# A change to a kernel

A Trainium2 kernel in raw Bass. Each change is traced through the code before it is run; then its result is given, and at the end why.

## The inputs

From the reference program:

~~~python
D_MODEL = 1024
BATCH = 1
SEQ = 512
DEPTH = 1
FOURIER_GROUPS = 4
FOURIER_WIDTH = D_MODEL // 2
FOURIER_GROUP_DIM = FOURIER_WIDTH // FOURIER_GROUPS
MLA_HEADS = 8
QK_NOPE_DIM = 64
QK_ROPE_DIM = 32
V_HEAD_DIM = (D_MODEL // 2) // MLA_HEADS
Q_LORA_RANK = 384
KV_LORA_RANK = 256
Q_BLOCK = 128
ROPE_THETA = 10000.0
D_FF = 2816
NORM_EPS = 1e-6
N_ADA = 9
W_IN_COLS = FOURIER_WIDTH + Q_LORA_RANK + KV_LORA_RANK + QK_ROPE_DIM + 2 * D_MODEL
SPLIT_1 = FOURIER_WIDTH
SPLIT_2 = SPLIT_1 + Q_LORA_RANK
SPLIT_3 = SPLIT_2 + KV_LORA_RANK
SPLIT_4 = SPLIT_3 + QK_ROPE_DIM
HEAD_DIM = 64
NSA_HEADS = 8
NSA_KV = 2
DSA_HEADS = 8
IDX_HEADS = 4
IDX_DIM = 64
CMP_LEN = 32
CMP_STRIDE = 16
CMP_HIDDEN = 2 * HEAD_DIM
SLC_LEN = 64
SLC_TOPN = 16
WIN = 512
DSA_TOPK = 256
D_FF_2 = 4 * D_MODEL
D_MIX = (NSA_HEADS + DSA_HEADS) * HEAD_DIM
EPS = 1e-6
SLC_Q_BLOCK = 16
NEG = -1e30
NSA_COLS = [NSA_HEADS * HEAD_DIM] + [NSA_KV * HEAD_DIM] * 6 + [NSA_HEADS * 3]
D_IN = sum(IN_COLS)
def setup_inputs(seed=0):
    out = dict(first_inputs(seed))
    for name, value in second_inputs(seed + 1).items():
        if name != "x":
            out[name + "_2"] = value
    return out
def setup_inputs(seed=0):
    import zlib
    import numpy as np
    out = dict(_drawn_inputs(seed))
    spreads = {}
    factors = {'ada_b': 4.127,
     'ffn1_norm': 8.0,
     'mix_norm': 8.0,
     'q_norm': 8.0,
     'w_q_up': 8.0,
     'kv_norm': 8.0,
     'w_kv_up': 4.817,
     'w_mla_out': 4.517,
     'ffn2_norm': 8.0,
     'b_ada_2': 3.469,
     'g_pre_mix_2': 4.467,
     'g_post_mix_2': 8.0,
     'g_pre_ffn_2': 8.0,
     'g_post_ffn_2': 8.0,
     'cmp_pe_k_2': 8.0,
     'cmp_pe_v_2': 56.514,
     'cmp_w1_k_2': 3.105,
     'cmp_w2_k_2': 3.165}
    for name, (base, spread) in spreads.items():
        noise = np.random.default_rng([zlib.crc32(name.encode()), seed]).standard_normal(out[name].shape)
        drawn = base * np.exp(spread * noise) if base else spread * noise
        out[name] = __import__('jax').numpy.asarray(drawn.astype(out[name].dtype))
    for name, factor in factors.items():
        out[name] = (out[name] * factor).astype(out[name].dtype)
    return out
~~~

## The kernel

This version passes the check below. Parts that the changes do not touch are left out, as marked.

~~~python
from contextlib import ExitStack
import numpy as np
import concourse.bass as bass
from concourse import mybir
F32 = mybir.dt.float32
F32R = mybir.dt.float32r
I32 = mybir.dt.int32
ALU = mybir.AluOpType
ACT = mybir.ActivationFunctionType
AX = mybir.AxisListType.X
P = 128
D = 1024
T = 512
NC = D // P
NQ = T // P
HT = T // 2
# ... lines 17 to 20 left out
QK = NOPE + ROPE_1
NSA_HEADS, NSA_KV, HD = 8, 2, 64
# ... lines 23 to 30 left out
SLOT = 2048
# ... lines 32 to 34 left out
PT_SLOT = 3 * PT_ROW + 512
# ... lines 36 to 44 left out
FFN_TILES = 2 * sum(ITERS) + 16
W_FFN1 = 0
W_MIX = W_FFN1 + FFN_TILES
# ... lines 48 to 54 left out
W_OUT = W_MLA + 2
W_FFN2 = W_OUT + 4
# ... lines 57 to 67 left out
ADA_START = len(START_STEPS)
# ... lines 69 to 74 left out
V_PE = 256
A_FFN1, A_MIX, A_FFN2, A_PREMIX, A_POSTMIX, A_PREFFN, A_POSTFFN, A_G1, A_G3 = range(0, 72, 8)
X_INIT, X_F1A, X_F1B, X_MIX, X_F2A, X_F2B, X_FINAL, X_ATT, X_END = range(0, 72, 8)
# ... lines 78 to 105 left out
def build(nc, a, out):
    ctx = ExitStack()
    base = -(-nc.sbuf_base // 512) * 512
    used = [base]
    def place(name, shape, dt=F32, at=None):
        n = 4 * int(np.prod(shape[1:]))
        if at is None:
            at = used[0]
            used[0] += -(-n // 32) * 32
        return nc.alloc_sbuf_tensor_at(name, shape, dt, offset=at)
    def sem(name):
        return ctx.enter_context(nc.semaphore(name))
    raw = place("raw", [P, 2, SLOT])
    w_hi = place("w_hi", [P, 2, SLOT], F32R)
    w_lo = place("w_lo", [P, 2, SLOT], F32R)
    xT = place("xT", [P, NC, T])
    h_hi = place("h_hi", [P, NC, T], F32R)
    h_lo = place("h_lo", [P, NC, T], F32R)
    tt = place("tt", [P, 2, T])
    sq = place("sq", [P, 2, T])
    rb = place("rb", [P, T])
    sq_sum = place("sq_sum", [P, T])
    std = place("std", [P, T])
    ones = place("ones", [P, P])
    kst = place("kst", [P, K_COLS])
    vec = place("vec", [P, 320])
    mod = place("mod", [P, 120])
    fac = place("fac", [P, 72])
    cT = place("cT", [P, 2, NC])
    xx = std[:, 2 * P:3 * P]
    warm = place("warm", [P, 1])
    tile_rows = vec[:, 121:122]
    x_sums = std[:, 3 * P:3 * P + NQ]
# ... lines 139 to 144 stand in the diff
    def at(kb):
        assert arena + kb * KB <= end, kb
        return int(arena + kb * KB)
# ... lines 148 to 151 left out
    g_hi = place("g_hi", [P, 16, T], F32R, at=at(0))
    g_lo = place("g_lo", [P, 16, T], F32R, at=at(32))
    sg = place("sg", [P, 2, T], at=at(64))
# ... lines 155 to 160 stand in the diff
    lat = place("lat", [P, 5, T], at=at(36))
    kr_raw = place("kr_raw", [QK, T], at=at(86))
    sq_sum2 = place("sq_sum2", [P, T], at=at(88))
# ... lines 164 to 227 left out
    ps = ctx.enter_context(nc.psum_tensor("ps", [P, 8, 512], F32))
    B_ADA, B_NORM, B_NORM2 = 4, 5, 6
# ... lines 230 to 232 left out
    ROWS_Q = P // NQ
    SCALED_BANKS = {1: (6, 7), 2: (6, 7), 3: (2, 3), 4: (4, 7)}
    def scaled(i, m):
        return ps[:, SCALED_BANKS[i][m % 2]] if i else tt[:, m % 2]
    def norm_bank(i):
        return B_NORM2 if i == 5 else B_NORM
# ... lines 239 to 241 left out
    raw_in = [sem("raw_in0"), sem("raw_in1")]
    hi_done = sem("hi_done")
    split_done = sem("split_done")
    tile_used = sem("tile_used")
# ... lines 246 to 253 left out
    x_ready, y_ready = sem("x_ready"), sem("y_ready")
    n_tr = sem("norm_turned")
    n_sq, n_acc, n_sum, n_std, n_inv, n_rb = (sem(f"norm_{s}") for s in ("sq", "acc", "sum", "std", "inv", "rb"))
    l_sq, l_acc, l_sum, l_std, l_inv, l_rb = (sem(f"lat_{s}") for s in ("sq", "acc", "sum", "std", "inv", "rb"))
    h_t, h_hi_done, h_lo_done = sem("h_t"), sem("h_hi_done"), sem("h_lo_done")
# ... lines 259 to 264 stand in the diff
    q_ev = sem("q_ev")
    win_mm, win_hi, win_free = sem("win_mm"), sem("win_hi"), sem("win_free")
    u_half, u_folded, u_low = sem("u_half"), sem("u_folded"), sem("u_low")
# ... lines 268 to 275 left out
        sem(s) for s in ("gate_mm", "gate_done", "yb_mm", "yb_read", "yb_sum", "yb_hi", "yb_lo"))
# ... lines 277 to 287 left out
    wo2_mm = sem("wo2_mm")
    ident = kst[:, K_ID:K_ID + P]
# ... lines 290 to 296 stand in the diff
        return ON_DVE * (i - 1 - (i > N_PREFFN)) + m + 1
    def last_added(i):
        return added(i - 1 if i == N_PREFFN else i, ON_DVE - 1)
# ... lines 300 to 304 left out
    def tile_plan():
# ... lines 306 to 330 left out
        def parts(*names):
            loads, c = [], 0
            for name, n in names:
                first = I2[name] if isinstance(name, str) else I2[name[0]] + name[1]
# ... lines 335 to 352 left out
    arrived = {}
    for n in range(N_TILES):
        loads_before[n % 2] += len(plan[n][0]) if n in plan else 1
        arrived[n] = 16 * loads_before[n % 2]
# ... lines 357 to 368 left out
    def slot(t, n, kc, cols):
        room = t[:, n % 2] if t is raw else split_room(n)[t is w_lo]
        return room[:, 0:kc * cols].rearrange("p (k c) -> p k c", c=cols)
# ... lines 372 to 375 left out
        for iters in ITERS:
# ... lines 377 to 380 left out
    def signal(ins, s, i, per, tiles=1):
        ins.then_inc(tile_used, tiles) if i % per == per - 1 else ins.then_inc(s, 1)
    def wait_product(eng, s, i, per, n0, tiles=1, before=0):
# ... lines 384 to 393 left out
    def wait_rot2(eng, i):
        if ROT2[i][1]:
            eng.wait_ge(tile_used, ROT2[i][0] + 1)
        else:
            eng.wait_ge(rp_mm, 4 + sum(1 - last for _, last in ROT2[:i + 1]))
    @block.sync
    def _(sp):
        sp.dma_start(kst[:, 0:P], a["kst"][:, 0:P]).then_inc(id_in, 16)
        x_rows = a["x"].rearrange("o (c p) d -> p (o c) d", p=P)
        for c in range(NQ):
            sp.dma_start(x_nat[:, c], x_rows[:, c]).then_inc(x_in[c], 16)
# ... lines 405 to 407 left out
        def load_ada(s):
            w, c = ada_rows(s)
            if s < ADA_START + 2:
                sp.wait_ge(row_summed, (1, 4)[s - ADA_START])
            else:
                sp.wait_ge(ada_summed, s - 1 - ROWS)
            sp.dma_start(ada[:, s % 2], w[:, :, c:c + 256]).then_inc(ada_in[s % 2], 16)
# ... lines 415 to 420 stand in the diff
            if not first:
                sp.wait_ge(split_done, n0 + 2 * i + u - 1)
            src = w[:, :, bass.ds((i + it0) * 256, 256)]
            sp.dma_start(slot(raw, n0 + u, NC, 256), src).then_inc(raw_in[(n0 + u) % 2], 16)
        def load_down(n0, w, k0, kc, j, u):
            n = n0 + 2 * j + u
            sp.wait_ge(split_done, n - 1)
            sp.dma_start(slot(raw, n, kc, 256), w[:, k0 + u * kc:k0 + u * kc + kc, 256 * j:256 * j + 256]).then_inc(raw_in[n % 2], 16)
        for i in range(2):
            halves, gate_w, up_w, down_w = ffn_tiles(i)
            for half, (n0, it0, iters) in enumerate(halves):
                i0 = 0
                s0 = (ADA_START, ADA_START + 16, 38, 50)[2 * i + half]
                if n0 == 0:
                    load_gu(0, 0, gate_w, 0, 0, first=True)
                    for q, s in enumerate(START_STEPS):
                        w, c = ada_rows(s)
                        if q == 7:
                            sp.wait_ge(row_summed, 1)
                        sp.dma_start(start_ada(q), w[:, :, c:c + 256]).then_inc(start_in[q], 16)
                        if q == 1:
                            load_gu(0, 0, up_w, 0, 1, first=True)
                    load_gu(0, 1, gate_w, 0, 0)
                    load_ada(s0)
                    load_ada(s0 + 1)
                    sp.dma_start(kst[:, P:K_COLS], a["kst"][:, P:K_COLS]).then_inc(kst_in, 16)
                    load_gu(0, 1, up_w, 0, 1)
# ... lines 448 to 454 stand in the diff
                        s = s0 + u
# ... lines 456 to 461 stand in the diff
                        load_down(n0 + 2 * iters, down_w, 2 * it0, kc, j, u)
                    if i == 0 and j % 2 == 0:
                        for u in range(2):
                            load_ada(s0 + 2 * iters + j + u)
            if i == 0:
                for n in range(W_MIX, W_FFN2):
                    load_tile(n)
            else:
                for n in range(W_IN2, W_FFN3):
                    load_tile(n)
                    if n == W_CMP[0]:
                        for j, name in enumerate(("cmp_w2_k_2", "cmp_w2_k_2", "cmp_w2_v_2")):
                            sp.wait_ge(split_done, n)
                            sp.dma_start(w2sb[:, j, :], a[name].rearrange("o p d -> p (o d)")).then_inc(w2_in, 16)
        up_w, down_w = w2d(a["w_up_2"]), w2d(a["w_down_2"])
        for half in range(2):
# ... lines 478 to 531 left out
    def turned(t):
        first = PT_SLOT * (2 * (t // 8 % 2) + t % 2)
# ... lines 534 to 541 left out
    def _(pool):
# ... lines 543 to 604 left out
        scaled = [0]
# ... lines 606 to 622 left out
        for half in range(2):
# ... lines 624 to 632 left out
    def _(pe):
# ... lines 634 to 637 left out
        def group(o, n, kc, cols, c0, m, xh, xl, k0=0, start=True, stop=True, middle=None):
            wh, wl = slot(w_hi, n, kc, cols), slot(w_lo, n, kc, cols)
# ... lines 640 to 645 left out
        def pair_of_groups(banks, n, h_ready, first_done=None, high_first=False, middle=None):
            wh, wl = slot(w_hi, n, NC, 256), slot(w_lo, n, NC, 256)
            for k in range(NC):
                if middle is not None and k == NC // 2:
                    middle()
                if high_first:
                    pe.wait_ge(h_hi_done, h_ready + k + 1)
                    for m in range(2):
                        c = slice(P * m, P * m + P)
                        pe.matmul(ps[:, banks[m]], wh[:, k, c], h_hi[:, k], start=k == 0, stop=False)
                        pe.matmul(ps[:, banks[m]], wl[:, k, c], h_hi[:, k], start=False, stop=False)
                pe.wait_ge(h_lo_done, h_ready + k + 1)
                for m in range(2):
                    c = slice(P * m, P * m + P)
                    if high_first:
                        last = pe.matmul(ps[:, banks[m]], wh[:, k, c], h_lo[:, k], start=False, stop=k == NC - 1)
                    else:
                        last = mm3(ps[:, banks[m]], wh[:, k, c], wl[:, k, c], h_hi[:, k], h_lo[:, k], k == 0, k == NC - 1)
                    if first_done is not None and k == NC - 1 and m == 0:
                        last.then_inc(first_done, 1)
            return last
# ... lines 667 to 680 left out
        def norm_sum(i):
            if i:
                pe.wait_ge(n_std, i)
            bank, plain = norm_bank(i), ones[:, 0:ROWS_Q]
            pe.wait_ge(n_acc, last_added(i))
            quarter_sums(bank, sq_sum2 if i == N_FINAL_PRE else sq_sum, plain, True, False)
            for m in range(ON_DVE, NC):
                if m == NC - 1 and i in IDLE_NORMS:
                    idle_products(4, 0)
                pe.wait_ge(n_sq, squared(i, m))
                weight = gain2[:, m:m + 1].broadcast_to([P, ROWS_Q]) if i == N_FINAL_PRE else plain
                last = quarter_sums(bank, sq[:, m % 2], weight, False, m == NC - 1)
            last.then_inc(n_sum, 1)
        def columns_spread(bank):
            for c in range(NQ):
                last = pe.matmul(ps[:, bank, P * c:P * c + P], rb[:, c:c + 1].broadcast_to([P, P]), ident,
                                 start=True, stop=True)
            return last
        def norm_turn(i):
            pe.wait_ge(n_std, i + 1)
            pe.transpose(ps[:, norm_bank(i), P:2 * P], std[:, 0:P], ident).then_inc(n_tr, 1)
        def norm_spread(i):
            if i == N_POSTMIX:
                pe.wait_ge(n_inv, i + 1)
                spread(norm_bank(i), rb[:, 0:P]).then_inc(n_rb, 1)
            else:
                if i in IDLE_NORMS:
                    idle_products(2, 0)
                norm_turn(i)
                if i in IDLE_NORMS:
                    idle_products(2, 0)
                pe.wait_ge(n_inv, i + 1)
                columns_spread(norm_bank(i)).then_inc(n_rb, 1)
                if i in IDLE_NORMS:
                    idle_products(7, 0)
        def final_sum():
            quarter_sums(B_NORM2, sq_sum, ones[:, 0:ROWS_Q], True, False)
            for m in range(ON_DVE, NC):
                last = quarter_sums(B_NORM2, sq[:, m % 2], ones[:, 0:ROWS_Q], False, m == NC - 1)
            last.then_inc(f_sum, 1)
# ... lines 721 to 726 stand in the diff
                pe.wait_ge(ada_rows_ev, i + (s - ADA_START) // 2)
            for q in range(NQ):
                last = pe.matmul(ps[ROWS_Q * q:ROWS_Q * q + ROWS_Q, B_ADA, 0:P], ones[:, 0:ROWS_Q],
                                 ada_sum[:, q // 2, P * (q % 2):P * (q % 2) + P], start=True, stop=True)
            last.then_inc(ada_mm, 2)
        pe.wait_ge(id_in, 16)
        for i in range(2 * NQ):
# ... lines 734 to 736 left out
            if i >= 4:
                pe.wait_ge(x_ready, X_INIT + i - 3)
# ... lines 739 to 776 left out
        def first_products(u, k):
            wh, wl = slot(w_hi, u, NC, 256), slot(w_lo, u, NC, 256)
# ... lines 779 to 813 left out
        def gate_up(i, half, it):
            f = ffn[i]
            n0, it0, iters = ffn_tiles(i)[0][half]
            x0 = ((X_F1A, X_F1B), (X_F2A, X_F2B))[i][half]
            s0 = (ADA_START, ADA_START + 16, 38, 50)[2 * i + half]
            for u in range(2):
                pe.wait_ge(split_done, it * 2 + (n0 + u + 1))
# ... lines 821 to 827 stand in the diff
            halves = ffn_tiles(i)[0]
            for half, (n0, it0, iters) in enumerate(halves):
                s0 = (ADA_START, ADA_START + 16, 38, 50)[2 * i + half]
                x0 = ((X_F1A, X_F1B), (X_F2A, X_F2B))[i][half]
                first = i == 0 and half == 0
                if first:
                    pe.wait_ge(split_done, 3)
                    pe.wait_ge(f["silu"], 2 + START)
                    pair_of_groups((0, 1), 2, 0).then_inc(tile_used, 1)
                    pe.wait_ge(mod_read, 4)
                    ada_pair(s0)
                    pe.wait_ge(split_done, 4)
                    pe.wait_ge(f["hid"], 2 + START)
                    pair_of_groups((2, 3), 3, 0).then_inc(tile_used, 1)
                    pe.wait_ge(split_done, 5)
                    pe.wait_ge(f["silu"], 4 + START)
                    pair_of_groups((0, 1), 4, 0, middle=lambda: ada_pair(s0 + 2)).then_inc(tile_used, 1)
                    pe.wait_ge(split_done, 6)
# ... lines 846 to 852 stand in the diff
                with pe.Fori(0, 2) as jj:
                    for jo in range(2):
                        pe.wait_ge(x_ready, jj * 4 + (x0 + 2 * jo - 2))
                        for u in range(2):
                            if i == 0 and jo == 1 and u == 1:
                                ada_pair(s0 + 2 * iters, jj)
                            n = n1 + 2 * jo + u
                            pe.wait_ge(split_done, jj * 4 + (n + 1))
                            pe.wait_ge(f["hid"], 2 * it0 + iters * (u + 1) + START)
                            for m in range(2):
                                last = group(ps[:, 2 * jo + m], n, iters, 256, P * m, P, g_hi, g_lo,
                                             k0=iters * u, start=u == 0, stop=u == 1)
                                if u == 1 and m == 0:
# ... lines 866 to 873 stand in the diff
            return group(ps[0:m, g % 4], n, kc, cols, c0, m, xh, xl)
        g = 0
        for j, outs in enumerate((((0, P), (P, P)), ((0, P), (P, P)), ((0, P), (64, QK)), ((0, P), (P, P)), ((0, P), (P, P)))):
# ... lines 877 to 884 stand in the diff
                    for i, (b, s) in enumerate(((B_NORM, sq_sum), (B_NORM2, sq_sum2))):
                        pe.wait_ge(l_acc, (3, 5)[i])
                        quarter_sums(b, s, ones[:, 0:ROWS_Q], True, True).then_inc(l_sum, 1)
                if g == 9:
                    pe.wait_ge(l_inv, 1)
                    spread(B_NORM, rb[:, 2 * P:3 * P])
                    spread(B_NORM2, rb[:, 3 * P:4 * P]).then_inc(l_rb, 1)
# ... lines 892 to 895 left out
        pe.wait_ge(split_done, n + 1)
        ch, cl = slot(w_hi, n, 1, 256)[:, 0], slot(w_lo, n, 1, 256)[:, 0]
        def along_d(gr):
            pe.wait_ge(win_free, g + gr - 3)
# ... lines 900 to 924 left out
        for j in range(2):
            n = W_FO + j
            pe.wait_ge(split_done, n + 1)
            wh, wl = slot(w_hi, n, 4, 512), slot(w_lo, n, 4, 512)
# ... lines 929 to 1034 left out
        for i in range(8):
            n = W_MLA + i // 4
            if i % 4 == 0:
                pe.wait_ge(split_done, n + 1)
            pe.wait_ge(gate_done, 13 + i) if i < 4 else pe.wait_ge(yb_read, i - 3)
            signal(group(ps[:, i % 4], n, 4, 512, P * (i % 4), P, o_hi, o_lo), yb_mm, i, 4)
        pe.wait_ge(split_done, W_OUT + 1)
        pe.wait_ge(yb_read, 6)
        wh, wl = slot(w_hi, W_OUT, NC, 256), slot(w_lo, W_OUT, NC, 256)
        for k in range(NC):
            pe.wait_ge(yb_lo, k + 1)
            for i in range(2):
                c = slice(P * i, P * i + P)
                last = mm3(ps[:, i], wh[:, k, c], wl[:, k, c], h_hi[:, k], h_lo[:, k], k == 0, k == NC - 1)
                if k == NC - 1:
                    signal(last, wo_mm, i, 2)
        for i in range(2, 8):
            n = W_OUT + i // 2
            if i % 2 == 0:
# ... lines 1054 to 1061 stand in the diff
        norm_spread(N_FINAL_PRE)
        r = [0]
        def proj(n, half, middle=None):
            i = ROT1 + r[0]
            if r[0] == 2:
                pe.wait_ge(n_std, N_FINAL_PRE + 1)
# ... lines 1068 to 1073 left out
        def next_tile(n):
            pe.wait_ge(split_done, n + 1)
# ... lines 1076 to 1078 left out
        signal(pair_of_groups((1, 0), n, 24, rp_mm, high_first=True), rp_mm, 1, 2)
# ... lines 1080 to 1124 left out
        def compress(j):
# ... lines 1126 to 1128 left out
            wh, wl = slot(w_hi, n, 16, P), slot(w_lo, n, 16, P)
# ... lines 1130 to 1236 left out
        plain = ones[:, 0:ROWS_Q]
# ... lines 1238 to 1257 left out
        def four_groups(n, h_ready):
            def products(k, u):
                wh, wl = slot(w_hi, n + u, NC, 256), slot(w_lo, n + u, NC, 256)
# ... lines 1261 to 1279 left out
        for half in range(2):
# ... lines 1281 to 1333 left out
    def norm_squares(act, i, ready, first, src, chunks=range(NC)):
        for m in chunks:
            act.wait_ge(ready, first + m + 1)
            if m >= 2:
                act.wait_ge(n_acc, added(i, m - 2))
            elif i > 1:
                act.wait_ge(n_acc, last_added(i - 1))
            act.activation(sq[:, m % 2], src[:, m], ACT.Square).then_inc(n_sq, 1)
    def norm_root(act, i):
        act.wait_ge(n_sum, i + 1)
        if i:
# ... lines 1345 to 1353 stand in the diff
        def rows(v, lo, n, r, c=0):
            src = v.rearrange("o (m p) -> (o m) p", p=P) if len(v.shape) == 2 else v.rearrange("(m p) -> m p", p=P)
# ... lines 1356 to 1368 left out
        act.activation(cT[:, 0, :], cT[:, 0, :], ACT.Silu).then_inc(c_ready, 1)
# ... lines 1370 to 1376 left out
        act.activation(std[:, 0:NQ], x_sums, ACT.Sqrt, scale=1.0 / D, bias=eps[:, 0:1]).then_inc(n_std, 1)
        for pair in range(4):
# ... lines 1379 to 1381 left out
            act.copy(ada_sum[:], ps[:, 7].rearrange("p (a b) -> p a b", a=2)).then_inc(row_ready, 1)
            mod_high(act, 0, 0, chunks=(2 * pair, 2 * pair + 1))
        def ada_columns(s, i=0):
            act.wait_ge(ada_mm, i * 2 + (s + 2))
            act.wait_ge(mod_in, i * (16 * NQ) + (MOD_START + 8 * NQ * (s - ADA_START)))
            act.copy(ada_rows, ps[:, B_ADA, 0:P]).then_inc(ada_rows_ev, 1)
            act.wait_ge(ada_rows_ev, i + ((s - ADA_START) // 2 + 1))
            for q in range(NQ):
                c = 2 * s + q
                dst = mod[:, c:c + 1] if isinstance(i, int) else mod[:, bass.ds(i * 4 + c, 1)]
                act.dma_start(dst, ada_rows[ROWS_Q * q:ROWS_Q * q + 1, :]).then_inc(mod_in, 16)
        def run_ffn(i):
# ... lines 1394 to 1400 stand in the diff
                        act.activation(sg[:, m], ps[:, m], ACT.Silu).then_inc(f["silu"], 1)
                    ada_columns(s0, it)
                if i == 0 and half == 0:
                    for v in range(2):
                        ada_columns(s0 + 2 * iters + 2 * v)
# ... lines 1406 to 1414 stand in the diff
                root_table(act)
# ... lines 1416 to 1421 stand in the diff
            act.wait_ge(l_acc, j - 1) if j >= 2 else act.wait_ge(n_sum, 2)
            act.activation(sq[:, j % 2], lat[:, j], ACT.Square).then_inc(l_sq, 1)
        def fold_high(j):
            wait_product(act, win_mm, 6 + j, 2, W_MIX)
            act.copy(upper_u[:, j % 2], ps[:, (6 + j) % 4, HT:T]).then_inc(u_half, 1)
            act.wait_ge(u_folded, 2 * j + 2)
            act.wait_ge(win_free, 7 + j)
            act.copy(u_hi[:, j], tt[:, j % 2]).then_inc(win_hi, 1)
        def along_d_high(j):
            wait_product(act, win_mm, j, 4, W_DFT_D, before=5)
            act.copy(a_hi[:, j], ps[:, (10 + j) % 4]).then_inc(win_hi, 1)
        def along_s_high(j):
            wait_product(act, win_mm, j, 4, W_DFT_S, before=8)
            act.copy(u_hi[:, j], ps[:, (14 + j) % 4]).then_inc(win_hi, 1)
        def latent_high(j):
            act.wait_ge(l_t, j + 1)
            act.copy(ln_hi[:, j], tt[:, j % 2]).then_inc(l_hi_done, 1)
# ... lines 1439 to 1492 left out
        def exps(t):
# ... lines 1494 to 1496 left out
            act.activation(p1[:, (t + 3) % P1_SLOTS], ps[:, B_S[t % len(B_S)]], ACT.Exp, bias=small1[:, 8 + t % 8:9 + t % 8],
                           scale=QK ** -0.5, accum_out=small1[:, 16 + t % 16:17 + t % 16]).then_inc(at_exp, 1)
# ... lines 1499 to 1503 left out
        def out_high(pair):
            act.wait_ge(at_pv, 4 * pair + 4)
            act.copy(o_hi[:, pair], ps[:, B_O[pair % 2]]).then_inc(o_hi_done, 1)
# ... lines 1507 to 1510 left out
        act.wait_ge(tile_used, W_QUP + 2)
# ... lines 1512 to 1521 left out
            act.activation(gate[:, i], ps[:, i % 4], ACT.Sigmoid).then_inc(gate_done, 1)
        for i in range(8):
# ... lines 1524 to 1531 stand in the diff
        norm_root(act, N_FINAL_PRE)
        act.wait_ge(f_sum, 1)
        act.activation(std[:, P:2 * P], ps[:, B_NORM2, 0:P], ACT.Sqrt, scale=1.0 / D, bias=eps[:, 0:1]).then_inc(f_std, 1)
        mod_high(act, 3, 72)
        def raw_copy(i):
# ... lines 1537 to 1539 left out
            act.copy(rp_raw2[:, b], ps[:, raw_bank(i)]).then_inc(rp_raw, 1)
            for lo in (0, HD):
                first, second = slice(lo, lo + 32), slice(lo + 32, lo + HD)
# ... lines 1543 to 1548 left out
        act.copy(sq_sum[:], ps[:, B_NORM2]).then_inc(f_kept, 1)
# ... lines 1550 to 1574 left out
        def blocks_high(j):
# ... lines 1576 to 1581 left out
            for rows, odd in ((lower, 0), (upper, 1)):
                first = V_PE + 32 * j + odd
# ... lines 1584 to 1650 left out
        for half in range(2):
# ... lines 1652 to 1665 left out
    def _(dve):
        count = [0]
        def step(ins):
            count[0] = count[0] + 1
            ins.then_inc(dve_step, 1)
            dve.wait_ge(dve_step, count[0])
        def column(t, c):
            return t[:, c:c + 1]
# ... lines 1674 to 1683 left out
        def norm_add(i, m):
            dve.wait_ge(n_sq, squared(i, m))
            src = sq[:, m % 2]
            if m == 0:
                if i:
                    dve.wait_ge(n_sum, i)
                if i > 1:
                    dve.wait_ge(n_acc, last_added(i - 1))
                if i == N_FINAL_PRE:
                    step(dve.tensor_scalar(sq_sum2[:], src, column(gain2, 0), None, ALU.mult))
                dve.tensor_copy(sq_sum[:], src).then_inc(n_acc, 1)
            else:
                dve.wait_ge(n_acc, added(i, m - 1))
                if i == N_FINAL_PRE:
                    step(dve.scalar_tensor_tensor(sq_sum2[:], src, column(gain2, m), sq_sum2[:], ALU.mult, ALU.add))
                dve.tensor_tensor(sq_sum[:], sq_sum[:], src, ALU.add).then_inc(n_acc, 1)
        def norm_inverse(i):
            if i == N_POSTMIX:
                dve.wait_ge(n_std, i + 1)
                dve.reciprocal(rb[:, 0:P], std[:, 0:P]).then_inc(n_inv, 1)
            else:
                dve.wait_ge(n_tr, i - (i > N_POSTMIX))
                dve.reciprocal(rb[:, 0:NQ], ps[:, norm_bank(i), P:2 * P:ROWS_Q]).then_inc(n_inv, 1)
        def norm_of(i):
            dve.wait_ge(n_rb, i + 1)
            return ps[:, norm_bank(i)]
        def chunks_then_add(i, chunk):
            for m in range(NC):
# ... lines 1712 to 1717 stand in the diff
                if m is not None:
                    if m >= 2:
                        dve.wait_ge(h_lo_done, 8 * i + m - 1)
                    dve.scalar_tensor_tensor(scaled(i, m), xT[:, m], column(fac, factor + m), inverse,
                                             ALU.mult, ALU.mult).then_inc(h_t, 1)
                if m != chunks[0]:
# ... lines 1724 to 1729 stand in the diff
            step(dve.tensor_scalar(running, w[:, 0], cT[:, c, 0:1], None, ALU.mult))
            for j in range(1, NC):
                ins = dve.scalar_tensor_tensor(dst if j == NC - 1 else running, w[:, j], cT[:, c, j:j + 1], running,
                                               ALU.mult, ALU.add)
                if j < NC - 1:
                    step(ins)
            ins.then_inc(ada_summed, 1)
        def ada_step(s, i=0, per=0):
            b = s % 2
            dve.wait_ge(ada_in[b], i * (8 * per) + 16 * ((s - ADA_START) // 2 + 1))
            dve.wait_ge(ada_mm, i * per + (s - 1))
            weighted_sum(ada_sum[:, b], ps[:, B_RUN, 256 * b:256 * b + 256], ada[:, b], 0 if s < ADA_1 else 1)
        def copy_x(m):
            dve.wait_ge(x_tr, m + 1)
            c, h = divmod(m, 2)
            dve.tensor_copy(xT[:, 4 * h:4 * h + 4, P * c:P * c + P],
                            ps[:, m % 4].rearrange("p (m t) -> p m t", t=P)).then_inc(x_ready, 1)
# ... lines 1747 to 1749 left out
        for lo, hi in ((0, 109), (128, 208), (256, 320)):
            ins = dve.tensor_copy(vec[:, lo:hi], ps[:, B_NORM2, lo:hi])
# ... lines 1752 to 1776 left out
        def add_product(bank, m, factor):
            dve.scalar_tensor_tensor(xT[:, m], ps[:, bank], column(fac, factor + m), xT[:, m],
                                     ALU.mult, ALU.add).then_inc(x_ready, 1)
        def block2_factors():
# ... lines 1781 to 1783 left out
            for dst, g, v in ((A_POSTMIX, 72 + 16, V_POSTMIX), (A_POSTFFN, 72 + 40, V_POSTFFN)):
                step(dve.tensor_tensor(fac[:, dst:dst + 8], mod[:, g:g + 8], vec[:, v:v + 8], ALU.mult))
            step(dve.tensor_tensor(fac[:, A_PREMIX:A_PREMIX + 8], fac[:, A_PREMIX:A_PREMIX + 8], vec[:, V_FINAL:V_FINAL + 8], ALU.mult))
        def run_ffn(i):
            f = ffn[i]
            for half, (n0, it0, iters) in enumerate(ffn_tiles(i)[0]):
# ... lines 1790 to 1799 stand in the diff
                        dve.wait_ge(f["silu"], it * 2 + (2 * it0 + m + 1 + START))
                        dve.wait_ge(tile_used, it * 2 + (n0 + 2))
                        k = 2 * it + m
                        dve.wait_ge(f["hid"], it * 2 + (2 * it0 + m + START))
                        step(dve.tensor_tensor(tt[:, m], sg[:, m], ps[:, 2 + m], ALU.mult))
# ... lines 1805 to 1810 stand in the diff
                    step(dve.tensor_scalar(fac[:, A_G1:A_G1 + 8], mod[:, 16:24], 0.5, None, ALU.mult))
# ... lines 1812 to 1818 stand in the diff
                            block2_factors()
                        if m == 2:
                            angles_turns(1, pos2[:])
# ... lines 1822 to 1825 left out
                    if i == 0 and m % 4 == 0:
                        for u in range(2):
                            ada_step(s0 + 2 * iters + m // 2 + u)
                    if m % 2:
                        dve.wait_ge(tile_used, n1 + 2 * (m // 2) + 2)
                    else:
                        dve.wait_ge(down_first, 4 * (2 * i + half) + m // 2 + 1)
                    add_product(m % 4, m, (A_G1, A_G3)[i])
                if half == 0:
# ... lines 1835 to 1842 stand in the diff
        norm_inverse(1)
        dve.wait_ge(ada_summed, ADA_STEPS_1 - ROWS)
        modulated(1, A_MIX, 24)
        read_mod(40, 72, V_ADA1 + 40, ADA_STEPS_1)
        read_mod(72, 2 * ADA_STEPS_1, V_ADA2, ADA_STEPS_1)
        gained(A_FFN2, 56, V_FFN2)
# ... lines 1849 to 1855 stand in the diff
            dve.wait_ge(l_sq, j + 1)
            s = sq_sum if j < 3 else sq_sum2
            if j in (0, 3):
                dve.wait_ge(n_sum, 2)
                dve.tensor_copy(s[:], sq[:, j % 2]).then_inc(l_acc, 1)
            else:
                dve.wait_ge(l_acc, j)
                dve.tensor_tensor(s[:], s[:], sq[:, j % 2], ALU.add).then_inc(l_acc, 1)
        def fold(j):
            f, u = tt[:, j % 2], ps[:, (6 + j) % 4]
            dve.wait_ge(u_half, j + 1)
            first, mirrored = u[:, 1:HT], upper_u[:, j % 2, HT - 1:0:-1]
            dve.tensor_tensor(f[:, 1:HT], first, mirrored, ALU.add).then_inc(u_folded, 1)
            dve.tensor_tensor(f[:, HT + 1:T], first, mirrored, ALU.subtract).then_inc(u_folded, 1)
            dve.tensor_copy(f[:, 0:T:HT], u[:, 0:T:HT]).then_inc(win_free, 1)
            dve.wait_ge(win_hi, j + 1)
            dve.tensor_tensor(u_lo[:, j], tt[:, j % 2], u_hi[:, j].bitcast(F32), ALU.subtract).then_inc(u_low, 1)
# ... lines 1873 to 2006 left out
        for m in range(NC + 1):
            if m < NC:
# ... lines 2009 to 2014 left out
                dve.tensor_tensor(tt[:, m % 2], gate[:, m], ya[:, m], ALU.add).then_inc(yb_sum, 1)
            if m >= 1:
# ... lines 2017 to 2019 left out
                dve.tensor_tensor(h_lo[:, k], tt[:, k % 2], h_hi[:, k].bitcast(F32), ALU.subtract).then_inc(yb_lo, 1)
        def mix_out(m):
# ... lines 2022 to 2028 stand in the diff
        norm_inverse(N_FINAL_PRE)
        modulated(3, A_PREMIX, 72)
# ... lines 2031 to 2043 left out
        def final_norm(m):
            dve.scalar_tensor_tensor(xT[:, m], xT[:, m], column(vec, V_FINAL + m), sq_sum[:],
                                     ALU.mult, ALU.mult).then_inc(x_ready, 1)
# ... lines 2047 to 2134 left out
        def cmp_scores(b):
# ... lines 2136 to 2138 left out
            for gr in range(2):
                ins = dve.tensor_tensor(s.rearrange("p (q g h n) -> p q g h n", q=2, g=2, n=32)[:, :, gr],
# ... lines 2141 to 2224 left out
        def add_normed(factor, first, inverse):
            def chunk(m):
                if m:
                    dve.wait_ge(x_ready, first + m)
                step(dve.scalar_tensor_tensor(tt[:, m % 2], y2[:, m], column(fac, factor + m), inverse, ALU.mult, ALU.mult))
                dve.tensor_tensor(xT[:, m], xT[:, m], tt[:, m % 2], ALU.add).then_inc(x_ready, 1)
# ... lines 2231 to 2268 left out
        for half in range(2):
# ... lines 2270 to 2284 left out
            def down(m):
# ... lines 2286 to 2326 left out
~~~

## The check

Each version is built for the chip and then run in the instruction-level simulator with its race detector on. The run must end, and the outputs must be finite and agree with the reference within bounds. A version can fail by a data race, a semaphore race, a deadlock, NaN or inf, wrong values, a read of memory that it has not written, or a refusal by the build. The simulator fills memory that was never written with NaN and refuses most reads of bytes that still belong to an earlier tile. The race detector takes semaphore waits and drains, with what follows from them, as order. Queue order serves between TensorE's matmuls and transposes, except in the row-tile case below; on another engine it does not order a compute instruction's write after an earlier compute instruction's read, whatever the distance. It also counts as data races, when nothing orders them, two engines on one PSUM bank and 32-partition quadrant, reads included; two matmuls from different row tiles of one tiling mode into one bank and quadrant; and two Pool instructions in which different Q7 cores both read or both write the same 16 partitions, the cores being counted from each operand's start partition. A wait on an engine's compute instruction covers its earlier compute instructions. Most reads of SBUF or PSUM bytes last written under another tensor's name are refused, padding included.

## Change 1, to the kernel above

~~~diff
--- before.py
+++ after.py
@@ -139,6 +139,8 @@
     ada_rows = rb[:, 2 * P:3 * P]
     eps, free, tiny = vec[:, 110:112], vec[:, 112:120], vec[:, 120:121]
     gain2, postmix2 = vec[:, 208:216], vec[:, 216:224]
+    shift_out = {1: vec[:, 224:226], 2: vec[:, 226:228]}
+    shift_sum = tt[:, 0, 0:256]
     arena = -(-used[0] // 512) * 512
     end = nc.sbuf_usable_end
     KB = 1024
@@ -155,6 +157,8 @@
     ada = place("ada", [P, 2, NC, 256], at=at(68))
     ada_sum = place("ada_sum", [P, 2, 256], at=at(84))
     ada_more = place("ada_more", [P, 5, NC, 256], at=at(24))
+    z_hi2 = place("z_hi2", [P, NC, T], F32R, at=at(0))
+    z_lo2 = place("z_lo2", [P, NC, T], F32R, at=at(48))
     ya = place("ya", [P, NC, T], at=at(0))
     ln_hi = place("ln_hi", [P, 5, T], F32R, at=at(16))
     ln_lo = place("ln_lo", [P, 5, T], F32R, at=at(26))
@@ -259,6 +263,8 @@
     xf_done, ff_done, cross_sum = (sem(f"second_{s}") for s in ("xf", "ff", "sums"))
     f_sum, f_std, f_inv, f_rb, f_kept = (sem(f"final_{s}") for s in ("sum", "std", "inv", "rb", "kept"))
     down_first = sem("down_first")
+    z_hi_done, z_lo_done, z_used, z_scaled, z_kept = (sem(f"plain_{s}") for s in ("high", "low", "used", "scaled", "kept"))
+    shift_summed, shift_mm = sem("shift_summed"), sem("shift_mm")
     l_t, l_hi_done, l_lo_done = sem("l_t"), sem("l_hi_done"), sem("l_lo_done")
     ffn = [{s: sem(f"ffn{i}_{s}") for s in ("silu", "hid")} for i in (1, 2)]
     f3 = {s: sem(f"ffn3_{s}") for s in ("relu", "sq", "hid")}
@@ -290,7 +296,8 @@
     N_FINAL_PRE = 3
     N_POSTMIX, N_PREFFN = 4, 5
     ON_DVE = NC - 2
-    IDLE_NORMS = (1, 2, N_FINAL_PRE)
+    IDLE_NORMS = (N_FINAL_PRE,)
+    PLAIN = {1: (W_MIX, A_MIX, 24, h_hi, h_lo), 2: (W_FFN2, A_FFN2, 48, z_hi2, z_lo2)}
     def squared(i, m):
         return NC * (i - 1 - (i > N_PREFFN)) + m + 1
     def added(i, m):
@@ -415,6 +422,8 @@
         def load_tile(n):
             loads, kc, cols = plan[n]
             sp.wait_ge(split_done, n - 1)
+            if n == W_MIX + 2:
+                sp.wait_ge(shift_summed, 1)
             for src, c0, m, p0, k0 in loads:
                 sp.dma_start(slot(raw, n, kc, cols)[p0:p0 + src.shape[0], k0:k0 + src.shape[1], c0:c0 + m], src).then_inc(raw_in[n % 2], 16)
         def load_gu(n0, i, w, it0, u, first=False):
@@ -448,7 +457,7 @@
                     load_ada(s0 + 2)
                     load_ada(s0 + 3)
                     i0 = 2
-                with sp.Fori(i0, iters) as it:
+                def load_step(it):
                     for u, w in enumerate((gate_w, up_w)):
                         load_gu(n0, it, w, it0, u)
                     for u in range(2):
@@ -456,6 +465,12 @@
                         w, c = ada_rows(s)
                         sp.wait_ge(ada_summed, it * 2 + (s - 1 - ROWS))
                         sp.dma_start(ada[:, s % 2], w[:, :, bass.ds(it * 512 + c, 256)]).then_inc(ada_in[s % 2], 16)
+                if n0 == W_FFN2:
+                    load_step(0)
+                    sp.wait_ge(shift_summed, 2)
+                    i0 = 1
+                with sp.Fori(i0, iters) as it:
+                    load_step(it)
                 kc = iters
                 for j in range(4):
                     for u in range(2):
@@ -721,6 +736,37 @@
         def final_spread():
             pe.wait_ge(f_inv, 1)
             spread(B_NORM2, rb[:, P:2 * P]).then_inc(f_rb, 1)
+        def plain_tile(i, banks, first_done=None):
+            n, _, _, zh, zl = PLAIN[i]
+            wh, wl = slot(w_hi, n, NC, 256), slot(w_lo, n, NC, 256)
+            pe.wait_ge(x_ready, (X_F1B, X_MIX)[i - 1] + 6)
+            for k in range(NC):
+                if k == 2:
+                    pe.wait_ge(shift_summed, i)
+                    for m in range(2):
+                        last = pe.matmul(ps[:, B_NORM2, m:m + 1], shift_sum[:, P * m:P * m + P], ones[:, 0:1],
+                                         start=True, stop=True)
+                    last.then_inc(shift_mm, 1)
+                    norm_sum(i)
+                elif k == 3:
+                    norm_turn(i)
+                elif k == 4:
+                    pe.wait_ge(n_inv, i + 1)
+                    columns_spread(norm_bank(i)).then_inc(n_rb, 1)
+                pe.wait_ge(z_hi_done, 8 * (i - 1) + k + 1)
+                for m in range(2):
+                    c = slice(P * m, P * m + P)
+                    pe.matmul(ps[:, banks[m]], wh[:, k, c], zh[:, k], start=k == 0, stop=False)
+                    pe.matmul(ps[:, banks[m]], wl[:, k, c], zh[:, k], start=False, stop=False)
+                pe.wait_ge(z_lo_done, 8 * (i - 1) + k + 1)
+                for m in range(2):
+                    c = slice(P * m, P * m + P)
+                    last = pe.matmul(ps[:, banks[m]], wh[:, k, c], zl[:, k], start=False, stop=k == NC - 1)
+                    if k == NC - 1 and m == 0 and first_done is not None:
+                        last.then_inc(first_done, 1)
+                if i == 1 and k < NC - 1:
+                    last.then_inc(z_used, 1)
+            last.then_inc(tile_used, 1)
         def ada_pair(s, i=0):
             pe.wait_ge(ada_summed, i * 2 + (s + 2 - ROWS))
             if s > ADA_START or not isinstance(i, int):
@@ -821,7 +867,7 @@
                 pe.wait_ge((f["silu"], f["hid"])[u], it * 2 + (2 * it0 + START))
                 if half:
                     pe.wait_ge(x_ready, x0 - 2 + 2 * u)
-                pair_of_groups((2 * u, 2 * u + 1), n0 + u, (0, 16)[i], high_first=u == 0 and half == 0 and i == 1).then_inc(tile_used, 1)
+                pair_of_groups((2 * u, 2 * u + 1), n0 + u, (0, 16)[i]).then_inc(tile_used, 1)
             ada_pair(s0, it)
         def run_ffn(i):
             f = ffn[i]
@@ -846,7 +892,14 @@
                     pe.wait_ge(f["hid"], 4 + START)
                     pair_of_groups((2, 3), 5, 0).then_inc(tile_used, 1)
                     ada_pair(s0 + 4)
-                with pe.Fori(3 if first else 0, iters) as it:
+                plain = n0 == W_FFN2
+                if plain:
+                    pe.wait_ge(split_done, n0 + 1)
+                    plain_tile(2, (0, 1))
+                    pe.wait_ge(split_done, n0 + 2)
+                    pair_of_groups((2, 3), n0 + 1, 16, high_first=True).then_inc(tile_used, 1)
+                    ada_pair(s0)
+                with pe.Fori(3 if first else 1 if plain else 0, iters) as it:
                     gate_up(i, half, it)
                 pe.wait_ge(f["silu"], 2 * (it0 + iters) + START)
                 n1 = n0 + 2 * iters
@@ -866,8 +919,6 @@
                                     last.then_inc(down_first, 1)
                             last.then_inc(tile_used, 1)
         run_ffn(0)
-        norm_sum(1)
-        norm_spread(1)
         def win_group(g, n, kc, cols, c0, m, xh, xl):
             if g >= 4:
                 pe.wait_ge(win_free, g - 3)
@@ -877,8 +928,11 @@
             n = W_MIX + j
             pe.wait_ge(split_done, n + 1)
             if j == 0:
-                signal(pair_of_groups((0, 1), n, 8, win_mm, high_first=True), win_mm, 1, 2)
-                g = 2
+                plain_tile(1, (0, 1), win_mm)
+                continue
+            if j == 1:
+                signal(pair_of_groups((2, 3), n, 8, win_mm, high_first=True), win_mm, 3, 2)
+                g = 4
                 continue
             for c0, m in outs:
                 if g == 8:
@@ -1054,8 +1108,6 @@
                 pe.wait_ge(split_done, n + 1)
             pe.wait_ge(yb_read, 5 + i) if i < 4 else pe.wait_ge(x_ready, X_MIX + i - 3)
             signal(group(ps[:, i % 4], n, NC, 256, P * (i % 2), P, h_hi, h_lo), wo_mm, i, 2)
-        norm_sum(2)
-        norm_spread(2)
         run_ffn(1)
         norm_sum(N_FINAL_PRE)
         final_sum()
@@ -1345,9 +1397,21 @@
             act.wait_ge(n_rb, i)
         act.activation(std[:, 0:P], ms[:] if i == N_PREFFN else ps[:, norm_bank(i), 0:P], ACT.Sqrt, scale=1.0 / D,
                        bias=(tiny if i == N_FINAL_PRE else eps)[:, 0:1]).then_inc(n_std, 1)
+    def plain_high(act, i, ready, first, chunks=range(NC)):
+        _, factor, _, zh, _ = PLAIN[i]
+        for m in chunks:
+            act.wait_ge(ready, first + m + 1)
+            act.activation(zh[:, m], xT[:, m], ACT.Identity, scale=fac[:, factor + m:factor + m + 1]).then_inc(z_hi_done, 1)
+    def keep_inverse(act, i):
+        act.wait_ge(n_rb, i + 1)
+        act.copy(sq_sum[:], ps[:, norm_bank(i)]).then_inc(z_kept, 1)
+    def wait_plain_used(eng, m):
+        eng.wait_ge(z_used, m + 1) if m < NC - 1 else eng.wait_ge(tile_used, W_MIX + 1)
     def mod_high(act, i, shift, chunks=range(NC)):
         for m in chunks:
             act.wait_ge(h_t, 8 * i + m + 1)
+            if i == 1:
+                wait_plain_used(act, m)
             act.activation(h_hi[:, m], scaled(i, m), ACT.Identity, bias=mod[:, shift + m:shift + m + 1]).then_inc(h_hi_done, 1)
     @block.scalar
     def _(act):
@@ -1394,7 +1458,13 @@
             f = ffn[i]
             for half, (n0, it0, iters) in enumerate(ffn_tiles(i)[0]):
                 s0 = (ADA_START, ADA_START + 16, 38, 50)[2 * i + half]
-                with act.Fori(0, iters) as it:
+                plain = n0 == W_FFN2
+                if plain:
+                    for m in range(2):
+                        act.wait_ge(z_scaled, m + 1)
+                        act.activation(sg[:, m], ps[:, m], ACT.Silu, bias=shift_out[2][:, m:m + 1]).then_inc(f["silu"], 1)
+                    ada_columns(s0)
+                with act.Fori(1 if plain else 0, iters) as it:
                     for m in range(2):
                         act.wait_ge(tile_used, it * 2 + (n0 + 1))
                         act.wait_ge(f["hid"], it * 2 + (2 * it0 + START))
@@ -1406,9 +1476,11 @@
             if i == 0:
                 root_table(act)
                 for v in range(2):
-                    norm_squares(act, 1, x_ready, X_F1B, xT, chunks=range(4 * v, 4 * v + 2))
-                    ada_columns(s0 + 2 * iters + 2 * v)
-                    norm_squares(act, 1, x_ready, X_F1B, xT, chunks=range(4 * v + 2, 4 * v + 4))
+                    for m in range(4 * v, 4 * v + 4):
+                        if m % 4 == 2:
+                            ada_columns(s0 + 2 * iters + 2 * v)
+                        norm_squares(act, 1, x_ready, X_F1B, xT, chunks=(m,))
+                        plain_high(act, 1, x_ready, X_F1B, chunks=(m,))
             else:
                 norm_squares(act, 3, x_ready, X_F2B, xT, chunks=range(4))
                 sines(tab2, 1)
@@ -1416,6 +1488,7 @@
                 norm_squares(act, 3, x_ready, X_F2B, xT, chunks=range(4, NC))
         run_ffn(0)
         norm_root(act, 1)
+        keep_inverse(act, 1)
         mod_high(act, 1, 24)
         for j in range(5):
             act.wait_ge(win_free, j + 1)
@@ -1524,8 +1597,11 @@
             act.wait_ge(yb_sum, i + 1)
             act.copy(h_hi[:, i], tt[:, i % 2]).then_inc(yb_hi, 1)
         root_table(act)
-        norm_squares(act, 2, x_ready, X_MIX, xT)
+        for m in range(NC):
+            norm_squares(act, 2, x_ready, X_MIX, xT, chunks=(m,))
+            plain_high(act, 2, x_ready, X_MIX, chunks=(m,))
         norm_root(act, 2)
+        keep_inverse(act, 2)
         mod_high(act, 2, 48)
         act.dma_start(pos2[:], a["positions_2"].broadcast_to([P, T])).then_inc(pos_in, 16)
         run_ffn(1)
@@ -1712,6 +1788,36 @@
                 chunk(m)
                 if m < ON_DVE:
                     norm_add(i, m)
+        def plain_low(i, m):
+            _, factor, _, zh, zl = PLAIN[i]
+            dve.wait_ge(z_hi_done, 8 * (i - 1) + m + 1)
+            dve.scalar_tensor_tensor(zl[:, m], xT[:, m], column(fac, factor + m), zh[:, m].bitcast(F32),
+                                     ALU.mult, ALU.subtract).then_inc(z_lo_done, 1)
+        def shift_sums(i):
+            n, _, shift, _, _ = PLAIN[i]
+            dve.wait_ge(raw_in[n % 2], arrived[n])
+            w = raw[:, n % 2].rearrange("p (k c) -> p k c", c=256)
+            step(dve.tensor_scalar(shift_sum, w[:, 0], column(mod, shift), None, ALU.mult))
+            for k in range(1, NC):
+                ins = dve.scalar_tensor_tensor(shift_sum, w[:, k], column(mod, shift + k), shift_sum, ALU.mult, ALU.add)
+                if k < NC - 1:
+                    step(ins)
+            ins.then_inc(shift_summed, 1)
+        def kept_inverse(i):
+            dve.wait_ge(z_kept, i)
+            return sq_sum[:]
+        def plain_chunks(i, chunk):
+            for m in range(NC):
+                chunk(m)
+                if m < ON_DVE:
+                    norm_add(i, m)
+                if m:
+                    plain_low(i, m - 1)
+                if m == ON_DVE - 1:
+                    shift_sums(i)
+            plain_low(i, NC - 1)
+            dve.wait_ge(shift_mm, i)
+            step(dve.tensor_copy(shift_out[i], ps[:, B_NORM2, 0:2]))
         def modulated(i, factor, shift, chunks=range(NC)):
             inverse = norm_of(i)
             for m in [*chunks, None]:
@@ -1724,6 +1830,8 @@
                     k = chunks[-1] if m is None else m - 1
                     dve.wait_ge(h_hi_done, 8 * i + k + 1)
                     dve.wait_ge(h_t, 8 * i + k + 1)
+                    if i == 1:
+                        wait_plain_used(dve, k)
                     dve.scalar_tensor_tensor(h_lo[:, k], scaled(i, k), column(mod, shift + k), h_hi[:, k].bitcast(F32),
                                              ALU.add, ALU.subtract).then_inc(h_lo_done, 1)
         def weighted_sum(dst, running, w, c):
@@ -1790,10 +1898,14 @@
                 s0 = (ADA_START, ADA_START + 16, 38, 50)[2 * i + half]
                 if i == 1 and half == 0:
                     dve.wait_ge(h_lo_done, 24)
+                plain = n0 == W_FFN2
+                if plain:
+                    dve.wait_ge(tile_used, n0 + 1)
+                    for m in range(2):
+                        dve.tensor_tensor(ps[:, m], ps[:, m], kept_inverse(2), ALU.mult).then_inc(z_scaled, 1)
                 start = count[0]
                 per = 14 + 4
-                with dve.Fori(0, iters) as it:
-                    count[0] = it * per + start
+                def hidden_step(it):
                     for u in range(2):
                         ada_step(s0 + u, it, 2)
                     for m in range(2):
@@ -1805,6 +1917,11 @@
                         step(dve.tensor_copy(g_hi[:, bass.ds(k, 1)], tt[:, m:m + 1]))
                         dve.tensor_tensor(g_lo[:, bass.ds(k, 1)], tt[:, m:m + 1], g_hi[:, bass.ds(k, 1)].bitcast(F32),
                                           ALU.subtract).then_inc(f["hid"], 1)
+                if plain:
+                    hidden_step(0)
+                with dve.Fori(1 if plain else 0, iters) as it:
+                    count[0] = it * per + start
+                    hidden_step(it)
                 count[0] = start + per * iters
                 if i == 0 and half == 0:
                     read_mod(16, 40, V_ADA1 + 16, ADA_START + 12)
@@ -1812,7 +1929,7 @@
                 x0 = ((X_F1A, X_F1B), (X_F2A, X_F2B))[i][half]
                 n1 = n0 + 2 * iters
                 def down(m):
-                    if i == 0 and half == 1 and m == 6:
+                    if i == 0 and half == 1 and m == 0:
                         gained(A_MIX, 32, V_MIX)
                     if i == 1 and half == 1:
                         if m == 0:
@@ -1835,8 +1952,10 @@
                     for m in range(NC):
                         down(m)
                     dve.wait_ge(x_ready, x0 + 8)
+                elif i == 0:
+                    plain_chunks(1, down)
                 else:
-                    chunks_then_add((1, 3)[i], down)
+                    chunks_then_add(3, down)
         step(dve.tensor_tensor(gain2[:], vec[:, V_FINAL:V_FINAL + 8], vec[:, V_FINAL:V_FINAL + 8], ALU.mult))
         step(dve.tensor_scalar(gain2[:], gain2[:], EPS, None, ALU.add))
         run_ffn(0)
@@ -1849,7 +1968,11 @@
         step(dve.tensor_scalar(fac[:, A_G3:A_G3 + 8], mod[:, 64:72], 0.5, None, ALU.mult))
         for j in range(5):
             wait_product(dve, win_mm, j, 2, W_MIX)
-            dve.tensor_copy(lat[:, j], ps[:, j % 4]).then_inc(win_free, 1)
+            if j < 2:
+                step(dve.tensor_tensor(ps[:, j], ps[:, j], kept_inverse(1), ALU.mult))
+                dve.tensor_scalar(lat[:, j], ps[:, j], shift_out[1][:, j:j + 1], None, ALU.add).then_inc(win_free, 1)
+            else:
+                dve.tensor_copy(lat[:, j], ps[:, j % 4]).then_inc(win_free, 1)
         wait_product(dve, win_mm, 5, 2, W_MIX)
         dve.tensor_copy(kr_raw[:], ps[0:QK, 1]).then_inc(win_free, 1)
         for j in range(5):
@@ -2022,7 +2145,7 @@
             wait_product(dve, wo_mm, m, 2, W_OUT)
             dve.scalar_tensor_tensor(xT[:, m], ps[:, m % 4], column(mod, 40 + m), xT[:, m],
                                      ALU.mult, ALU.add).then_inc(x_ready, 1)
-        chunks_then_add(2, mix_out)
+        plain_chunks(2, mix_out)
         norm_inverse(2)
         modulated(2, A_FFN2, 48)
         run_ffn(1)
~~~

### Trace

1. The diff in order.
 - New views `shift_out` (vec columns 224 to 227) and `shift_sum` (`tt[:, 0, 0:256]`).
 - New tensors `z_hi2` at KB 0 and `z_lo2` at KB 48, 16 KiB each, overlaying g_hi, g_lo and ya.
 - New semaphores: z_hi_done, z_lo_done, z_used, z_scaled, z_kept, shift_summed, shift_mm.
 - `IDLE_NORMS` shrinks to norm 3; `PLAIN` maps norms 1 and 2 to tiles W_MIX and W_FFN2.
 - SP: tile W_MIX+2 waits for shift_summed 1; `load_step(0)` is peeled for W_FFN2, followed by a wait for shift_summed 2.
 - PE: `plain_tile` (banks 0 and 1, bank 6 for the shift, bank 5 for the norm); norm_sum and norm_spread of 1 and 2 removed; tiles W_MIX and W_MIX+1 handled apart; first gate/up step of FFN2 peeled.
 - ACT: plain_high, keep_inverse (bank 5 to sq_sum), wait_plain_used in mod_high, peeled Silu with a bias.
 - DVE: plain_low, shift_sums, kept_inverse, plain_chunks, wait_plain_used in modulated, z_scaled, peeled hidden step, gained(A_MIX) moved to m == 0, and a scaled evacuation of lat[0] and lat[1].

2. Raw slot lifetime. `shift_sums(1)` waits `raw_in[n % 2]` for `arrived[W_MIX]` and reads `raw[:, n % 2]`. The next load into that slot is tile W_MIX+2, and it carries `sp.wait_ge(shift_summed, 1)`. For norm 2, `load_step(0)` loads W_FFN2 and W_FFN2+1; SP then waits for shift_summed 2 before trip 1 loads W_FFN2+2. Could the peeled ada loads block that? For s = 38 and 39 the waits are ada_summed >= 37 - ROWS and 38 - ROWS, meaning steps 36 and 37, which are earlier. DVE therefore reaches shift_sums without SP waiting on it in a circle.

3. Shift product. `shift_sum` is [128, 256], each half is a 128 by 128 stationary operand, and `ones[:, 0:1]` is the moving one. The result is sum over p of sum over k of w times shift, per output column, in bank 6 columns 0 and 1. Two starts in one bank clear only bits, as the Trainium skill's PSUM page states, so column 0's data stays. DVE copies it out after `dve.wait_ge(shift_mm, i)`, stepped. Does modulated's use of banks 6 and 7 collide? It is issued on DVE after that stepped copy, and PE is past shift_mm, so this closes. `tt[:, 0]` is next written after shift_mm too.

4. Coefficients. plain_high(1) reads fac at A_MIX+m after x_ready X_F1B+m+1. `gained(A_MIX, 32, V_MIX)` now runs at down(0), before the first `add_product`, and mod 16 to 39 was read in half 0. Shift columns 24 to 31 fall in the same range. For norm 2, columns 48 to 55 and A_FFN2 are set after FFN1. Closed.

5. Progress of `plain_tile(1)`. Its entry needs x_ready X_F1B+6, i.e. down(5), which also frees banks 0 and 1. k = 0 and 1 need z_hi_done and z_lo_done 1 and 2, supplied at m = 0 to 2. k = 2 needs shift_summed 1 (DVE at m = 5), then n_acc to m = 5 and n_sq through m = 7. ACT's square m = 7 needs n_acc of m = 5; DVE's down(6) and down(7) use PE products already issued. k = 3 needs n_std 2, after ACT's last square and plain_high. k = 4 needs n_inv 2: DVE leaves plain_chunks once plain_low(7) and shift_mm are met, then runs norm_inverse(1). No cycle.

6. Overwriting the plain operand. h_hi[m] is rewritten by mod_high(1) after `wait_plain_used`: z_used m+1 for m up to 6, tile_used W_MIX+1 for m = 7. PE increments z_used for k = 0 to 6, seven times, and tile_used at the end. modulated carries the same wait before writing h_lo. For norm 2 the operands are z_hi2 and z_lo2. g_hi[0] is written only after tile_used n0+2, past both first tiles. ya is read by DVE before mix_out, and ACT writes z_hi2 after x_ready from mix_out. Other tenants of KB 48 to 64 are in omitted lines.

7. Counts for W_MIX. plain_tile passes first_done = win_mm at k = 7, m = 0 and tile_used on the last. For tile W_MIX+1, `pair_of_groups((2, 3), n, 8, win_mm, high_first=True)` increments win_mm, and `signal(..., 3, 2)` gives tile_used since 3 % 2 == 1. g then resumes at 4. Agrees with the two-per-tile pattern.

8. Who touches bank 5 after `columns_spread(norm_bank(1)).then_inc(n_rb, 1)`? norm_bank(1) is B_NORM = 5. PE's increment takes n_rb to 2.
 - ACT after norm_root(1): `act.wait_ge(n_rb, i + 1)`, i.e. 2, then `act.copy(sq_sum[:], ps[:, norm_bank(i)])`, reading all 512 columns and 128 partitions of bank 5.
 - DVE after norm_inverse(1): modulated(1) takes `inverse = norm_of(i)`, which is `dve.wait_ge(n_rb, i + 1)`, i.e. 2, and `return ps[:, norm_bank(i)]`. For m = 0 it issues `scalar_tensor_tensor(scaled(i, m), xT[:, m], ..., inverse, ...)`, reading bank 5 on all partitions and writing bank 6.
 Both are released by the same increment.

9. Does anything order the two? ACT to DVE: z_kept is waited for only in kept_inverse, first called at the lat loop, long after modulated(1). h_hi_done is waited for only after the m = 1 read has been issued. The m = 0 and m = 1 reads thus come before any DVE wait on an ACT instruction past keep_inverse. DVE to ACT: mod_high waits for h_t, but stands after the copy in ACT's order. The waits between, `ada_summed` and n_tr, do not concern the copy. So the ACT copy and DVE's m = 0 read are unordered on every schedule.

10. Are two reads a fault? The check counts two engines on one bank and quadrant, reads included. The Trainium skill's PSUM page says the same of silicon: ScalarE reading against VectorE reading one bank and quadrant raises the collision error, and readers mostly get wrong data. Before the change ACT touched bank 5 for norms 1 and 2 only in norm_root, ahead of n_std, so DVE's read was alone. The suspicion stands.

11. The remainder. norm 2 repeats the fault: keep_inverse(2) and modulated(2) both wait for n_rb 3 and read bank 5. sq_sum itself is sound: PE's reads end before n_sum, and the lat products that read it are stepped before DVE rewrites it. The in-place product on banks 0 and 1 in FFN2 is fenced by tile_used n0+1 on the way in and z_scaled on the way out. Each has one PSUM input, which is legal.

12. Weighing. Raw slots, counts, progress and overlays close where printed. The bank 5 read pair does not: same release, no wait between, all quadrants, first met at norm 1. The forecast is a data race, ScalarE's keep_inverse copy against VectorE's modulated read of PSUM bank 5.

Verdict before the run: it fails with a data race (chance of passing: 5 in 100).

### Result

The version failed with a data race.

~~~text
PsumBankConflict: PSUM bank conflict (core 0): Activation READ(ps) and the earlier DVE READ(ps) both use PSUM bank 5, partitions 0-31, and nothing orders them: the earlier instruction is DVE instruction #406 and engine Activation is only synchronized with DVE instructions through #404.
Prior Instruction I-10766 : DVE TensorScalarPtr out=[dt.float32@ps_set+3584:[[4096, 128], [1, 512]]] in=[dt.float32@xT_52_set+512:[[4096, 128], [1, 512]], dt.float32@fac_64_set+9:[[72, 128], [1, 1]], dt.float32@ps_set+2560:[[4096, 128], [1, 512]]] op0=AluOpType.mult reverse0=False op1=AluOpType.mult reverse1=False apply_transpose=False is_tensor_scalar_addr=False is_scalar_tensor_tensor=True is_tensor_tensor_scan=False negate_second_output=False  update:S[h_t]++1
Current Instruction I-8720 : ACT TensorCopy wait:S[norm_rb]>=2 out=[dt.float32@sq_sum_58_set:[[512, 128], [1, 512]]] in=[dt.float32@ps_set+2560:[[4096, 128], [1, 512]]]  update:S[plain_kept]++1
~~~

## Trying a fix

Steps 8 to 10 found this fault: the Activation instruction I-8720, waiting for norm_rb >= 2, is `keep_inverse(1)`, and the DVE instruction I-10766 is a read by `modulated(1)`, both in bank 5. Step 11 names the norm 2 repeat; `norm_of` must wait for `z_kept` in both.

~~~diff
--- before.py
+++ after.py
@@ -1783,4 +1783,6 @@
         def norm_of(i):
             dve.wait_ge(n_rb, i + 1)
+            if i in PLAIN:
+                dve.wait_ge(z_kept, i)
             return ps[:, norm_bank(i)]
         def chunks_then_add(i, chunk):
~~~

`z_kept` rises on completion of the copy, so every bank 5 read in `modulated` follows it, for norms 1 and 2. The counts are 1 and 2. The copy needs only PE's `n_rb`, whose `n_inv` VectorE has already given, so no cycle arises. The remaining risk is a second fault in the new overlays, most of all `z_lo2` at KB 48, or in the early products, whose neighbours stand in left-out lines. Chance of passing: 72 in 100.

The patched version passed the check.

The patched version passed in the simulator and was not run on a chip. The wait cures the fault: the ScalarE copy completes before the first read of bank 5 in `modulated`, for norm 1 and norm 2 alike. It gives up only the overlap of that copy with those reads, which was the fault, and keeps the whole change. The later waits on `z_kept` in `kept_inverse` now hold already. No other printed place needs mending.

## Why change 1 failed

The deciding rule is the check's own: two engines on one PSUM bank and 32-partition quadrant conflict unless something orders them, reads included. Before the change ScalarE's part in bank 5 for norms 1 and 2 ended in `norm_root`, and its `n_std` increment led through TensorE's turn and spread to VectorE's read.

A chip could give wrong data where the two reads overlap: the Trainium skill's PSUM page measured ScalarE reads against VectorE reads raising the collision error, mostly with wrong data.

The trace in hindsight. The deciding steps are 8 and 9, and they hold. The message names the m = 1 read, which step 9 covers. Step 6 left the other tenants of KB 48 to 64 to omitted lines; the patched version keeps `z_lo2` there and passed, which settles that doubt for the simulator only. It likewise keeps the raw slot fences, counts and progress of steps 2, 5 and 7. Step 11's norm 2 pair was never reported by itself; the same patched line orders it.

To carry over. When a change gives a second engine a read of a PSUM bank, list every access by another engine to the same bank and 32-partition quadrants, starting with those that the same semaphore increment releases, and look for waits that order each pair, directly or through other engines, because ScalarE and VectorE reads of one bank and quadrant collide too.
